# A change to a kernel

A Trainium2 kernel in Tile. Each change is traced through the code before it is run; then its result is given, and at the end why.

## The inputs

From the reference program:

~~~python
D_MODEL = 1024
BATCH = 1
SEQ = 256
DEPTH = 2
CHUNK = 64
MEM_LEN = 256
Q_BLOCK = 128
RMS_EPS = 1e-6
DA_HEADS = 8
DA_QK_DIM = 64
DA_V_DIM = 2 * DA_QK_DIM
DA_QK_WIDTH = DA_HEADS * 2 * DA_QK_DIM
DA_WIDTH = DA_HEADS * DA_V_DIM
POOL_WINDOWS = (2, 4, 8, 16)
POOL_GROUPS = 4
POOL_GROUP_DIM = 128
POOL_WIDTH = POOL_GROUPS * POOL_GROUP_DIM
MEM_HEADS = 4
MEM_HEAD_DIM = 128
MEM_WIDTH = MEM_HEADS * MEM_HEAD_DIM
N_BRANCHES = 3
IN_WIDTH = 2 * DA_QK_WIDTH + DA_WIDTH + POOL_WIDTH + MEM_WIDTH
D_FF_DENSE = 2816
N_EXPERTS = 8
TOP_K = 2
D_FF_EXPERT = 3584
N_DENSE = (DEPTH + 1) // 2
N_MOE = DEPTH // 2
kernel_name = "hybrid_diffattn_pool_memxattn_moe"
_drawn_inputs = setup_inputs
def setup_inputs(seed: int = 0) -> dict:
    key = jax.random.key(seed)
    ks = iter(jax.random.split(key, 40))
    def nrm(shape, scale):
        return jax.random.normal(next(ks), shape, jnp.float32) * scale
    def gain(shape):
        return 1.0 + nrm(shape, 0.1)
    D = D_MODEL
    return {
        "x": nrm((BATCH, SEQ, D), 1.0),
        "mem": nrm((BATCH, MEM_LEN, D), 1.0),
        "norm_mix": gain((DEPTH, D)),
        "norm_mem": gain((DEPTH, D)),
        "norm_ffn": gain((DEPTH, D)),
        "w_in": nrm((DEPTH, D, IN_WIDTH), D ** -0.5),
        "w_gate": nrm((DEPTH, D, N_BRANCHES * D), D ** -0.5),
        "b_gate": nrm((DEPTH, N_BRANCHES * D), 0.1),
        "da_q_norm": gain((DEPTH, 2, DA_QK_DIM)),
        "da_k_norm": gain((DEPTH, 2, DA_QK_DIM)),
        "da_lam_q1": nrm((DEPTH, DA_QK_DIM), 0.1),
        "da_lam_k1": nrm((DEPTH, DA_QK_DIM), 0.1),
        "da_lam_q2": nrm((DEPTH, DA_QK_DIM), 0.1),
        "da_lam_k2": nrm((DEPTH, DA_QK_DIM), 0.1),
        "da_out_norm": gain((DEPTH, DA_V_DIM)),
        "pool_w": nrm((DEPTH, POOL_GROUPS, POOL_GROUP_DIM, POOL_GROUP_DIM), POOL_GROUP_DIM ** -0.5),
        "pool_scale": gain((DEPTH, POOL_WIDTH)),
        "mem_q_norm": gain((DEPTH, MEM_HEAD_DIM)),
        "mem_k_norm": gain((DEPTH, MEM_HEAD_DIM)),
        "w_mem_kv": nrm((DEPTH, D, 2 * MEM_WIDTH), D ** -0.5),
        "w_br_da": nrm((DEPTH, DA_WIDTH, D), DA_WIDTH ** -0.5),
        "w_br_pool": nrm((DEPTH, POOL_WIDTH, D), POOL_WIDTH ** -0.5),
        "w_br_mem": nrm((DEPTH, MEM_WIDTH, D), MEM_WIDTH ** -0.5),
        "w_out": nrm((DEPTH, D, D), D ** -0.5),
        "ffn_w1": nrm((N_DENSE, D, D_FF_DENSE), D ** -0.5),
        "ffn_w3": nrm((N_DENSE, D, D_FF_DENSE), D ** -0.5),
        "ffn_w2": nrm((N_DENSE, D_FF_DENSE, D), D_FF_DENSE ** -0.5),
        "moe_router": nrm((N_MOE, D, N_EXPERTS), D ** -0.5),
        "moe_w1": nrm((N_MOE, N_EXPERTS, D, D_FF_EXPERT), D ** -0.5),
        "moe_w3": nrm((N_MOE, N_EXPERTS, D, D_FF_EXPERT), D ** -0.5),
        "moe_w2": nrm((N_MOE, N_EXPERTS, D_FF_EXPERT, D), D_FF_EXPERT ** -0.5),
    }
def setup_inputs(seed=0):
    import zlib
    import numpy as np
    out = dict(_drawn_inputs(seed))
    spreads = {}
    factors = {'norm_mem': 4.319,
     'mem_q_norm': 3.409,
     'mem_k_norm': 2.996,
     'da_lam_q1': 2.761,
     'da_lam_k1': 4.401,
     'da_lam_q2': 8.0,
     'da_lam_k2': 8.0}
    for name, (base, spread) in spreads.items():
        noise = np.random.default_rng([zlib.crc32(name.encode()), seed]).standard_normal(out[name].shape)
        drawn = base * np.exp(spread * noise) if base else spread * noise
        out[name] = __import__('jax').numpy.asarray(drawn.astype(out[name].dtype))
    for name, factor in factors.items():
        out[name] = (out[name] * factor).astype(out[name].dtype)
    return out
~~~

## The kernel

This version passes the check below. Parts that the changes do not touch are left out, as marked.

~~~python
import math
from collections import deque
from contextlib import ExitStack
import numpy as np
import concourse.bass as bass
import concourse.tile as tile
from concourse import mybir
from concourse._compat import with_exitstack
F32 = mybir.dt.float32
F32R = mybir.dt.float32r
I32 = mybir.dt.int32
BF16 = mybir.dt.bfloat16
AF = mybir.ActivationFunctionType
OP = mybir.AluOpType
AX = mybir.AxisListType
D = 1024
# ... lines 17 to 21 left out
FF = 2816
NE = 8
FE = 3584
STEPS = [(e, c) for e in range(NE) for c in range(FE // 512)]
# ... lines 26 to 33 stand in the diff
         ("da_k_norm", 2), ("da_out_norm", 2), ("mem_q_norm", 2), ("mem_k_norm", 2))
# ... lines 35 to 48 stand in the diff
        for c in range(0, 3072, 1024):
            wide("w_in", l, 0, D, c)
        wide("w_gate", l, 0, D, 1024)
        wide("w_br_pool", l, 0, 512, 0)
        wide("w_gate", l, 0, D, 2048)
        wide("w_br_mem", l, 0, 512, 0)
        wide("w_gate", l, 0, D, 0)
        for t in ("w_br_da", "w_out"):
            for c in range(0, D, 512):
                tall(t, l, 0, D, c)
        if l == 0:
            for c in range(0, FF, 512):
                pair("ffn_w1", "ffn_w3", 0, D, c, min(512, FF - c))
            for c in range(0, D, 512):
                tall("ffn_w2", 0, 0, FF, c)
    where = {}
    for i in range(len(STEPS) + 1):
# ... lines 66 to 81 stand in the diff
    for k in ("moe_router", "moe_w1", "moe_w3", "moe_w2"):
        a[k] = a[k][0]
    units = plan()[0]
# ... lines 85 to 93 stand in the diff
        out[name] = np.ascontiguousarray(t.reshape(2, 128, D).transpose(1, 0, 2))
        out[name + "_t"] = np.ascontiguousarray(t.T.reshape(8, 128, S).transpose(1, 0, 2))
    out["gains"] = np.ascontiguousarray(np.concatenate([a[n].reshape(-1, 128) for n, _ in GAINS]).T)
    out["lam"] = np.ascontiguousarray(np.stack([a["da_lam_" + n] for n in ("q1", "k1", "q2", "k2")], 1))
    out["pool_w"] = np.ascontiguousarray(a["pool_w"].transpose(0, 2, 1, 3))
    out["moe_router"] = np.ascontiguousarray(a["moe_router"].reshape(8, 128, NE).transpose(1, 0, 2))
    out["b_gate"] = np.ascontiguousarray(a["b_gate"])
    i, j = np.arange(128)[:, None], np.arange(256)[None]
    out["ident"] = np.eye(128, dtype=np.float32)
    dist = np.abs(j - i - 128).astype(np.float32)
    dist[:64, 192:] = 1e30
    out["bias"] = np.stack([dist * np.float32(2.0 ** -(h + 1)) for h in range(HEADS)], 1)
    band = np.zeros((128, 4, 272), np.float32)
    for g, wd in enumerate(WINDOWS):
        t = np.arange(144)[None]
        m = (t >= i) & (t < i + wd)
        band[:, g, :144] = np.where(m, np.float32(1.0) / np.minimum(t + 1, wd).astype(np.float32), np.float32(0))
        band[:, g, 144:] = np.where(m[:, :128], np.float32(1.0 / wd), np.float32(0))
        band[:, g, :128] -= np.eye(128, dtype=np.float32)
        band[:, g, 144:] -= np.eye(128, dtype=np.float32)
    out["band"] = band
    return out
# ... lines 116 to 122 stand in the diff
    def src(self, u, c, w):
        return bass.AP(tensor=self.w.tensor, offset=self.w.offset + u // 2 * 128 * 2048 + c,
                       ap=[[2048, 128], [1, w]])
    def widen(self, tags, uses=None):
        for t in tags:
            self.slots[t] = [self.take(t), uses]
            self.free.append(self.slots[t])
    def retire(self, tags):
        for t in tags:
            slot = self.slots.pop(t)
            if slot in self.free:
                self.free.remove(slot)
            slot[1] = 1
    def load(self, most=99):
        while self.loaded < self.total and self.free and most:
            slot = self.free.popleft()
            u, n = self.loaded, 2
            raw = slot[0]()
            ends = {0: (0, 512, 1024, 2048), self.total - 2: (0, 1024, 1536, 2048)}.get(u, (0, 2048))
            for c, e in zip(ends, ends[1:]):
                self.nc.sync.dma_start(raw[:, c:e], self.src(u, c, e - c))
            for i in range(n):
                self.raws[u + i] = (raw[:, i * 1024:(i + 1) * 1024], slot if i == n - 1 else None)
            self.loaded += n
            most -= 1
    def split(self, upto):
        nc = self.nc
        while self.split_ < self.total and self.split_ < upto:
            u = self.split_
            src, slot = self.raws.pop(u)
            pair = self.pairs.popleft()
            self.pairs.append(pair)
            t = pair()
            w = 512 if u in (0, self.total - 1) else 1024
            for c in range(0, 1024, w):
                sl = slice(c, c + w)
                nc.scalar.activation(t[:, 0, sl], src[:, sl], AF.Copy)
# ... lines 160 to 173 stand in the diff
@with_exitstack
def trunk(ctx: ExitStack, tc: tile.TileContext, a, out, stage=99):
    nc = tc.nc
    const = ctx.enter_context(tc.tile_pool(name="const", bufs=1))
    ring = ctx.enter_context(tc.tile_pool(name="ring", bufs=1))
    accp = ctx.enter_context(tc.tile_pool(name="accp", bufs=1, space=bass.MemoryType.PSUM))
    def ap(t, offset, dims):
        return bass.AP(tensor=t.tensor, offset=t.offset + offset, ap=dims)
    work = ctx.enter_context(tc.tile_pool(name="work", bufs=1))
    psd = ctx.enter_context(ExitStack())
    pt = psd.enter_context(tc.tile_pool(name="pt", bufs=1, space=bass.MemoryType.PSUM))
    def tbank(name="tb", shape=(128, 512)):
        return pt.tile(list(shape), F32, tag="t", name=name, bufs=3)
    def obank(name="ob", shape=(128, 512)):
        return pt.tile(list(shape), F32, tag="o", name=name, bufs=1)
    def big(tag):
        return [work.tile([128, 8, 256], F32R, tag=tag + str(i), name="big" + tag) for i in range(2)]
    def own(tag, shape, dt=F32, name=None):
        return work.tile(list(shape), dt, tag=tag, name=name or tag)
    def s4(shape, name="s4"):
        return work.tile(list(shape), F32, tag="S4", name=name, bufs=3)
    def junk():
        return work.tile([128, 512], F32, tag="junk", name="junk", bufs=2)
# ... lines 197 to 203 stand in the diff
    W.widen(("E5", "E7", "bias"), 1)
    W.pairs.extend(lambda i=i: ring.tile([128, 2, 1024], F32R, tag=f"pair{i}", name="pair") for i in range(PAIRB))
    warm = work.tile([128, 512], BF16, tag="junk", name="warm", bufs=2)
    nc.vector.memset(warm, 0.0)
    warmp = obank("warmp")
    for _ in range(WARM):
        nc.tensor.matmul(warmp, warm[:, :128], warm, start=True, stop=True)
    x = const.tile([128, 2, D], F32, name="x")
    cols = const.tile([128, NGAIN], F32, name="cols")
    ident = const.tile([128, 128], F32, name="ident")
    band = own("band", [128, 4, 272])
    lamv = own("bb", [128, DEPTH, 4, 64])
    x0T, mem0T, mem0 = own("E0", [128, 8, S]), own("E1", [128, 8, S]), own("E2", [128, 2, D])
# ... lines 217 to 238 left out
    def col(name, l, i=0):
        r0, per = ncol[name]
        return cols[:, r0 + l * per + i:r0 + l * per + i + 1]
# ... lines 242 to 245 left out
    def const_scalars():
        r0 = ncol["da_q_norm"][0]
        nc.vector.tensor_scalar(qcol, cols[:, r0:r0 + 2], -0.125, None, op0=OP.mult)
        r0 = ncol["mem_q_norm"][0]
# ... lines 250 to 261 left out
    fa, fb = deque(), deque()
    hold = {}
    def pump():
        for f in (fa, fb):
            if f:
                f.popleft()()
# ... lines 268 to 270 left out
    def evac_split(src, hi, lo, c=None):
        if c is None:
            nc.scalar.activation(hi, src, AF.Copy)
            nc.vector.tensor_tensor(lo, src, hi.bitcast(F32), OP.subtract)
        else:
            nc.scalar.activation(hi, src, AF.Copy, scale=c)
            nc.vector.scalar_tensor_tensor(lo, src, c, hi.bitcast(F32), op0=OP.mult, op1=OP.subtract)
    def run(units, stat, accs, ntb=2, after=None, begin=True, end=True, done={}):
        started = set()
        last = {}
        for u, ps in enumerate(units):
            for i, p in enumerate(ps):
                last[p[1]] = (u, i)
        for u, ps in enumerate(units):
            hi, lo = W.next()
            ends = u in (0, len(units) - 1)
            for tb in range(ntb):
                grps = [[p] for p in ps]
                if not ends:
                    grps = [[p for p in ps if p[0] == k] for k in sorted({p[0] for p in ps})]
                for grp in grps:
                    sh, sl = stat(grp[0][0], tb)
                    for n_, (s, w) in enumerate(((sh, hi), (sh, lo), (sl, hi))):
                        for p in grp:
                            k, b, off, n = p
                            nc.tensor.matmul(accs(tb, b)[:, :n], s, w[:, off:off + n],
                                             start=begin and (tb, b) not in started,
                                             stop=end and n_ == 2 and last[b] == (u, ps.index(p)))
                            started.add((tb, b))
            if u in done:
                done[u]()
            if u == len(units) - 1 and after is not None:
                after()
            pump()
    WIDE8 = [[(k, 0, 0, 512), (k, 1, 512, 512)] for k in range(8)]
    WIDE4 = WIDE8[:4]
    def pairs_of(n):
        q = 512 // n
        return [[(k + i, b, (2 * i + b) * n, n) for i in range(q) for b in range(2)] for k in range(0, 8, q)]
    def part(t):
        return t if isinstance(t, list) else [t[:, 0], t[:, 1]]
    def st_of(t):
        t = part(t)
        return lambda k, tb: (t[0][:, k, tb * 128:(tb + 1) * 128], t[1][:, k, tb * 128:(tb + 1) * 128])
    def acc_tile():
        return [accp.tile([128, 512], F32, tag="acc", name="acc", bufs=4) for _ in range(2)]
    def flat(t):
        return t.rearrange("p a b -> p (a b)")
    def run_wide(st, ep, units=WIDE8):
        acc = [acc_tile(), acc_tile()]
        run(units, st_of(st), lambda tb, b: acc[tb][b], 2, lambda: ep(acc))
    def run_tall(stat, nk, ep):
        acc = acc_tile()
        units = [[(k, 0, 0, 512), (k + 1, 0, 512, 512)] for k in range(0, nk, 2)]
        run(units, stat, lambda tb, b: acc[tb], 2, lambda: ep(acc))
    def to_T(src, half, dst, gain, l, whole=False):
# ... lines 327 to 343 left out
        for tb in range(2):
# ... lines 345 to 348 left out
        nc.vector.tensor_scalar(f, f, scale, EPS, op0=OP.mult, op1=OP.add)
# ... lines 350 to 388 left out
        for tb, b, sl in banks():
# ... lines 390 to 395 left out
        pm = own("E3", [128, 2, D])
# ... lines 397 to 445 left out
            mt[qb, hp] = work.tile([128, 2, 2, 128], F32, tag="at", name="mptS", bufs=2)
# ... lines 447 to 479 left out
        bias = hold["bias"]
# ... lines 481 to 529 left out
            at = work.tile([128, 2, 128], F32, tag="at", name="at", bufs=2)
# ... lines 531 to 558 left out
        of = own("of", [128, 2, 8])
# ... lines 560 to 579 left out
        fa.extend([lambda i=i: da_step(i) for i in range(19)])
        fa.extend([da_norm_a, lambda: da_norm_b(0), lambda: da_norm_b(1), lambda: None])
        fa.extend([lambda hp=hp: da_T(hp) for hp in range(4)])
# ... lines 583 to 587 left out
            def ep(acc):
                for tb, b, sl in banks():
                    nc.vector.scalar_tensor_tensor(th[:, tb, sl], acc[tb][b], rx[:, tb:tb + 1], bb[:, sl],
                                                   op0=OP.mult, op1=OP.add)
                for tb in range(2):
                    nc.scalar.activation(th[:, tb], th[:, tb], AF.Tanh, scale=0.5)
# ... lines 594 to 625 left out
        sl = slice(half * 512, (half + 1) * 512)
        for tb in range(2):
# ... lines 628 to 640 left out
    def ffn(rx, h2T, nxt, ready):
        gts = []
        for c in range(6):
            n = min(512, FF - c * 512)
            nb = n // 128
            acc = [acc_tile(), acc_tile()]
            units = pairs_of(n)
            gt = own(f"E{c}", [128, 2, nb, 256], F32R)
            gts.append(gt)
            gs = []
            def ep():
                for tb in range(2):
                    g = s4([128, 512], "g")
                    nc.scalar.activation(g[:, :n], acc[tb][0][:, :n], AF.Silu, scale=rx[:, tb:tb + 1])
                    nc.vector.scalar_tensor_tensor(g[:, :n], acc[tb][1][:, :n], rx[:, tb:tb + 1], g[:, :n],
                                                   op0=OP.mult, op1=OP.mult)
                    gs.append(g)
# ... lines 658 to 674 left out
    def finish(queues, x=x):
        for h in range(2):
            sl = slice(h * 512, (h + 1) * 512)
# ... lines 678 to 683 left out
    rx = [own(f"rx{i}", [128, 2]) for i in range(4)]
# ... lines 685 to 696 left out
    parts = mix(0, hT, rx[0], mT, rm)
# ... lines 698 to 700 left out
        fa.append(lambda half=half: to_T(x, half, hold["h2T"], "norm_ffn", 0))
# ... lines 702 to 716 left out
        fa.append(lambda half=half: to_T(x, half, hold["hT"], "norm_mix", 1))
# ... lines 718 to 723 left out
    parts = mix(1, hold["hT"], rx[2], hold["mT"], rm)
    W.widen(("E0", "E1", "E3"))
    W.widen(("E2",), 1)
    W.widen(("bias",))
    misc = own("band", [128, 1088], name="misc")
    used = [0]
    def ms(shape):
        n = int(np.prod(shape[1:]))
        t = misc[:, used[0]:used[0] + n]
        used[0] += n
        assert used[0] <= 1088
        if len(shape) > 2:
            names = "abcd"[:len(shape) - 1]
            t = t.rearrange(f"p ({' '.join(names)}) -> p {' '.join(names)}", **dict(zip(names, shape[1:])))
        return t
    low = ms([128, 2 * NE, NE])
# ... lines 740 to 747 stand in the diff
    tri = own("tri", [128, 128], BF16)
    nc.vector.tensor_scalar(tri, trif, 0.0, None, op0=OP.is_gt)
    ones = own("ones", [128, 128], BF16)
    nc.vector.memset(ones, 1.0)
    wr = ms([128, 8, NE])
    nc.gpsimd.dma_start(wr, a["moe_router"])
    h2T = [own(t, [128, 8, 256], F32R, name="h2T") for t in ("E6", "E7")]
    lgp = []
    wrs = own("wrs", [128, 2, 8 * NE], F32R)
    evac_split(wr.rearrange("p a b -> p (a b)"), wrs[:, 0], wrs[:, 1])
    def logits(half):
        if half == 0:
            lgp.append(obank("lgp", (128, 256)))
        for k in range(half * 4, half * 4 + 4):
            for i, (a_, b_) in enumerate(((0, 0), (1, 0), (0, 1))):
                nc.tensor.matmul(lgp[0][:NE], wrs[:, a_, k * NE:(k + 1) * NE], h2T[b_][:, k, :],
                                 start=k == 0 and i == 0, stop=k == 7 and i == 2)
    def ready_moe(half):
        fa.append(lambda half=half: (to_T(x, half, h2T, "norm_ffn", 1), logits(half)))
    ss = branch_end(1, *parts, ready_moe, lambda: W.widen(("E4", "E5", "A1", "A0")))
    drain()
    W.widen(("B0", "B1"))
    W.load()
    if stage == 2:
        finish((nc.gpsimd, nc.gpsimd))
        return
    lg = ms([128, 2, NE])
    lgs = work.tile([128, 256], F32, tag="at", name="lgs", bufs=2)
    nc.scalar.activation(lgs[:NE], lgp[0][:NE], AF.Copy)
    lgt = tbank("lgt", (128, 2, NE))
    for tb in range(2):
        nc.tensor.transpose(lgt[:, tb], lgs[:NE, tb * 128:(tb + 1) * 128], ident[:NE, :NE])
    nc.vector.tensor_copy(lg, lgt)
    psd.close()
    pm = ctx.enter_context(tc.tile_pool(name="pm", bufs=1, space=bass.MemoryType.PSUM, reuse_waits="tile"))
    def mbank(name, shape=(128, 512)):
        return pm.tile(list(shape), F32, tag="m", name=name, bufs=2)
    shape = [128, 2, NE, NE]
    beats, equal, rank = ms([128, 2 * NE, NE]), ms([128, 2 * NE, NE]), ms([128, 2 * NE])
# ... lines 787 to 791 left out
    nc.vector.tensor_tensor(equal, equal, low, OP.mult)
    nc.vector.tensor_tensor(beats, beats, equal, OP.add)
    nc.vector.tensor_reduce(rank, beats, axis=AX.X, op=OP.add)
    sel = own("sel", [128, 2, NE], BF16)
    nc.vector.tensor_scalar(sel.rearrange("p t a -> p (t a)"), rank, 2.0, None, op0=OP.is_lt)
    pos = mbank("pos", (128, 3, NE))
# ... lines 798 to 800 left out
    for tb in range(2):
        nc.tensor.matmul(pos[:, 2], ones, sel[:, tb], start=tb == 0, stop=tb == 1)
    place = ms([128, 2, NE])
    nc.vector.scalar_tensor_tensor(place, pos[:, :2], 1.0, sel, op0=OP.add, op1=OP.mult)
# ... lines 805 to 867 stand in the diff
    def b8(t):
        return t[:, :, None].to_broadcast([128, 2, NE])
    for j in range(2):
        nc.vector.tensor_scalar(oh[:, j].rearrange("p t a -> p (t a)"), rank, float(j), None, op0=OP.is_equal)
        nc.vector.tensor_tensor(tmp, oh[:, j], lg, OP.mult)
        nc.vector.tensor_reduce(vm[:, j], tmp, axis=AX.X, op=OP.add)
    nc.vector.tensor_tensor(vm[:, 1], vm[:, 1], vm[:, 0], OP.subtract)
    nc.vector.tensor_tensor(vm[:, 1], vm[:, 1], rx[3], OP.mult)
    nc.scalar.activation(gates[:, 1], vm[:, 1], AF.Exp)
    nc.vector.tensor_scalar(gates[:, 0], gates[:, 1], 1.0, None, op0=OP.add)
    nc.vector.reciprocal(gates[:, 0], gates[:, 0])
    nc.vector.tensor_tensor(gates[:, 1], gates[:, 1], gates[:, 0], OP.mult)
    nc.vector.tensor_tensor(comb, oh[:, 0], b8(gates[:, 0]), OP.mult)
    nc.vector.tensor_tensor(tmp, oh[:, 1], b8(gates[:, 1]), OP.mult)
# ... lines 882 to 1057 stand in the diff
    from concourse.bass_utils import run_bass_kernel_spmd
    nc = bacc.Bacc("TRN2", target_bir_lowering=False, num_devices=1)
    arrays, aps = {}, {}
    for name, v in lay(inputs).items():
        arrays[f"in_{name}_dram"] = v
        aps[name] = nc.dram_tensor(f"in_{name}_dram", v.shape, mybir.dt.from_np(v.dtype), kind="ExternalInput").ap()
    out = nc.dram_tensor("out_0_dram", (1, S, D), F32, kind="ExternalOutput").ap()
# ... lines 1065 to 1068 left out
~~~

## The check

Each version is built for the chip and then run in the instruction-level simulator with its race detector on. The run must end, and the outputs must be finite and agree with the reference within bounds. A version can fail by a data race, a semaphore race, a deadlock, NaN or inf, wrong values, a read of memory that it has not written, or a refusal by the build. The simulator fills memory that was never written with NaN and refuses most reads of bytes that still belong to an earlier tile. Tile gives a tile its slot at its first write; tiles of one tag take their slots in the order in which the code first writes them, while other ready work may be reordered; a deadlock over slots is found when the kernel is built.

## Change 1, to the kernel above

~~~diff
--- before.py
+++ after.py
@@ -26,8 +26,8 @@
 WARM = 12
 RAWB = 4
 PAIRB = 4
-LAST = STEPS[-1]
-UPW = {s: 256 if s == STEPS[0] else 512 for s in STEPS}
+SLOTS = 96
+LANES = np.arange(512).reshape(4, 4, 32)
 def lam_init(layer):
     return 0.8 - 0.6 * math.exp(-0.3 * layer)
 GAINS = (("norm_mix", 16), ("norm_mem", 16), ("norm_ffn", 16), ("pool_scale", 8), ("da_q_norm", 2),
@@ -35,14 +35,20 @@
 NGAIN = sum(n for _, n in GAINS)
 def plan():
     units = []
+    def block(t, m, r, c, n):
+        return (t, m, np.arange(r, r + 128), np.arange(c, c + n))
     def wide(t, m, r0, rows, c0):
-        units.extend([(t, m, r0 + r, c0, 1024)] for r in range(0, rows, 128))
+        units.extend([block(t, m, r0 + r, c0, 1024)] for r in range(0, rows, 128))
     def tall(t, m, r0, rows, c0):
-        units.extend([(t, m, r0 + r, c0, 512), (t, m, r0 + r + 128, c0, 512)] for r in range(0, rows, 256))
+        units.extend([block(t, m, r0 + r, c0, 512), block(t, m, r0 + r + 128, c0, 512)] for r in range(0, rows, 256))
     def pair(t1, t3, m, rows, c0, n):
         step = 512 // n * 128
-        units.extend([(t, m, r + q, c0, n) for q in range(0, step, 128) for t in (t1, t3)]
+        units.extend([block(t, m, r + q, c0, n) for q in range(0, step, 128) for t in (t1, t3)]
                      for r in range(0, rows, step))
+    def lanes(e, parts):
+        per = 512 // sum(len(p) for p in parts)
+        units.extend([(t, e, np.arange(r + q, r + q + 128), p) for q in range(0, per * 128, 128)
+                      for p in parts for t in ("moe_w1", "moe_w3")] for r in range(0, D, per * 128))
     for l in range(DEPTH):
         wide("w_in", l, 0, D, 3072)
         wide("w_mem_kv", l, 0, D, 0)
@@ -66,16 +72,15 @@
         if i < len(STEPS):
             e, c = STEPS[i]
             where["up", e, c] = len(units)
-            for h in range(0, 512, UPW[e, c]):
-                pair("moe_w1", "moe_w3", e, D, c * 512 + h, UPW[e, c])
+            if i == 0:
+                lanes(e, [LANES[:, :2].transpose(1, 0, 2).ravel()])
+                lanes(e, [LANES[j, 2:].ravel() for j in range(4)])
+            else:
+                lanes(e, [c * 512 + LANES[j].ravel() for j in range(4)])
         if i >= 1:
             e, c = STEPS[i - 1]
             where["down", e, c] = len(units)
-            if (e, c) == LAST:
-                for h in range(0, D, 512):
-                    tall("moe_w2", e, c * 512, 512, h)
-            else:
-                wide("moe_w2", e, c * 512, 512, 0)
+            units.extend([("moe_w2", e, c * 512 + LANES[:, q].ravel(), np.arange(D))] for q in range(4))
     return units, where
 def lay(inputs):
     a = {k: np.asarray(v) for k, v in inputs.items()}
@@ -85,9 +90,9 @@
     w = np.empty((len(units) // 2, 128, 2048), np.float32)
     for i, u in enumerate(units):
         at = i % 2 * 1024
-        for name, m, r, c, n in u:
-            w[i // 2, :, at:at + n] = a[name][m, r:r + 128, c:c + n]
-            at += n
+        for name, m, r, c in u:
+            w[i // 2, :, at:at + len(c)] = a[name][m][np.ix_(r, c)]
+            at += len(c)
     out = {"w": w}
     for name in ("x", "mem"):
         t = a[name].reshape(S, D)
@@ -116,7 +121,8 @@
 class Stream:
     def __init__(self, nc, w, take):
         self.nc, self.w, self.take, self.slots = nc, w, take, {}
-        self.total = len(plan()[0])
+        units, where = plan()
+        self.total, self.whole = len(units), where["up", 0, 0] + 4
         self.raws, self.parts = {}, {}
         self.loaded = self.split_ = self.used = 0
         self.free, self.pairs = deque(), deque()
@@ -160,14 +166,19 @@
                 nc.vector.tensor_tensor(t[:, 1, sl], src[:, sl], t[:, 0, sl].bitcast(F32), OP.subtract)
             self.parts[u] = (t[:, 0], t[:, 1])
             self.split_ += 1
-            if slot:
-                if slot[1]:
-                    slot[1] -= 1
-                if slot[1] != 0:
-                    self.free.append(slot)
-                self.load()
+            self.give(slot)
+    def give(self, slot):
+        if slot:
+            if slot[1]:
+                slot[1] -= 1
+            if slot[1] != 0:
+                self.free.append(slot)
+            self.load()
+    def raw(self):
+        self.used += 1
+        return self.raws.pop(self.used - 1)
     def next(self):
-        self.split(self.used + len(self.pairs))
+        self.split(min(self.whole, self.used + len(self.pairs)))
         u = self.used
         self.used += 1
         return self.parts.pop(u)
@@ -197,7 +208,7 @@
     def small(shape, name="sm"):
         return work.tile(list(shape), F32, tag="sm" + "_".join(map(str, shape[1:])), name=name, bufs=4)
     def raw_slot(tag):
-        pool = ring if tag.startswith("raw") else work
+        pool = ring if tag.startswith(("raw", "pair")) else work
         return lambda: pool.tile([128, 2048], F32, tag=tag, name="raw")
     W = Stream(nc, a["w"], raw_slot)
     W.widen([f"raw{i}" for i in range(RAWB)])
@@ -740,8 +751,9 @@
     nc.gpsimd.iota(low, pattern=[[0, 2], [1, NE], [-1, NE]], base=0, channel_multiplier=0,
                    allow_small_or_imprecise_dtypes=True)
     nc.vector.tensor_scalar(low, low, 0.0, None, op0=OP.is_gt)
-    slot = ms([128, 2, 128])
-    nc.gpsimd.iota(slot, pattern=[[128, 2], [1, 128]], base=1, channel_multiplier=0,
+    slot, more = ms([128, SLOTS]), ms([128, 2, 128])
+    nc.gpsimd.iota(slot, pattern=[[1, SLOTS]], base=1, channel_multiplier=0, allow_small_or_imprecise_dtypes=True)
+    nc.gpsimd.iota(more, pattern=[[128, 2], [1, 128]], base=SLOTS + 1, channel_multiplier=0,
                    allow_small_or_imprecise_dtypes=True)
     trif = ms([128, 128])
     nc.gpsimd.iota(trif, pattern=[[1, 128]], base=0, channel_multiplier=-1, allow_small_or_imprecise_dtypes=True)
@@ -805,63 +817,50 @@
     cmax = ms([128, 1])
     nc.vector.tensor_reduce(cmax, pos[:, 2], axis=AX.X, op=OP.max)
     rstd_of(rx[3], ss)
-    state = {}
-    def prep_a(es):
-        g = own("bb", [128, 2, len(es), 128], F32R, name="G")
+    xs = [own(t, [128, 2, D], F32R, name="xs") for t in ("B0", "B1")]
+    for tb in range(2):
+        evac_split(x[:, tb], xs[0][:, tb], xs[1][:, tb], rx[3][:, tb:tb + 1])
+    G, XG, GT = {}, {}, []
+    def prep_g(es):
+        g = own("bb", [128, 2, len(es), SLOTS], F32R, name="G")
         for tb in range(2):
             for j, e in enumerate(es):
-                nc.vector.tensor_scalar(g[:, tb, j], slot[:, 0], place[:, tb, e:e + 1], None, op0=OP.is_equal)
-        for e in es:
-            state[e] = {"g": g}
-    def prep_t(es):
-        gt = work.tile([128, len(es), 2, 128], F32R, tag="at", name="GT", bufs=2)
-        rs = small([128, 2], "rs")
+                nc.vector.tensor_scalar(g[:, tb, j], slot, place[:, tb, e:e + 1], None, op0=OP.is_equal)
         for j, e in enumerate(es):
-            g = [state[e]["g"][:, tb, j].bitcast(F32) for tb in range(2)]
-            t = mbank("gTp", (128, 3, 128))
-            for tb in range(2):
-                nc.tensor.transpose(t[:, tb], g[tb], ident)
-            for tb in range(2):
-                nc.tensor.matmul(t[:, 2, :1], g[tb], rx[3][:, tb:tb + 1], start=tb == 0, stop=tb == 1)
-            nc.scalar.activation(gt[:, j], t[:, :2], AF.Copy)
-            nc.vector.tensor_copy(rs[:, j:j + 1], t[:, 2, :1])
-            state[e]["gt"], state[e]["rs"] = gt[:, j], rs[:, j:j + 1]
-    xs_ = []
-    def halve_x():
-        xs_.extend(own(t, [128, 2, D], F32R, name="xs") for t in ("B1", "A0"))
+            G[e] = g[:, :, j]
+        G[tuple(es)] = g.rearrange("p t a b -> p t (a b)")
+    def prep_t(e):
+        if not GT:
+            GT.append(own("E5", [SLOTS, NE, 2, 128], F32R, name="GT"))
+        t = mbank("gTp", (128, 2, 128))
         for tb in range(2):
-            evac_split(x[:, tb], xs_[0][:, tb], xs_[1][:, tb])
-    def gather(t, k, g):
-        ps = [(p[:, tb, k * 128:(k + 1) * 128], g[:, tb]) for p in xs_ for tb in range(2)] if xs_ else [
-            (x[:, tb, k * 128:(k + 1) * 128], g[:, tb].bitcast(F32)) for tb in range(2)]
-        for i, (s, m) in enumerate(ps):
-            nc.tensor.matmul(t, s, m, start=i == 0, stop=i == len(ps) - 1)
-    def prep_b(es, q):
-        n = len(es)
-        if q == 0:
-            if n == 2:
-                xg = [own(t, [128, 8, 256], F32R, name="xg") for t in ("E6", "E7")]
-            else:
-                xg = part(own("E2" if es[0] == 0 else "E6", [128, 2, 8, 128], F32R, name="xg"))
-            for j, e in enumerate(es):
-                state[e]["xg"] = [t[:, :, j * 128:(j + 1) * 128] for t in xg]
-            state["xg"] = xg
-        g = state[es[0]]["g"].rearrange("p t a b -> p t (a b)")
-        xg = state["xg"]
-        t = mbank("xgp", (128, 4 // n, n * 128))
-        for i in range(4 // n):
-            k = 4 // n * q + i
-            gather(t[:, i], k, g)
-        for i in range(4 // n):
-            k = 4 // n * q + i
-            evac_split(t[:, i], xg[0][:, k], xg[1][:, k], col("norm_ffn", 1, k))
-    def gathers(es):
-        return [lambda q=q: prep_b(es, q) for q in range(2 * len(es))]
-    prep_a([0])
-    g0 = state[0]["g"]
-    for f in gathers([0]):
+            nc.tensor.transpose(t[:SLOTS, tb], G[e][:, tb].bitcast(F32), ident)
+        nc.scalar.activation(GT[0][:, e], t[:SLOTS], AF.Copy)
+    def gather(es, homes):
+        n = len(es) * SLOTS
+        per = 1 if n > 128 else 4
+        each = 8 // len(homes)
+        def part(k0):
+            if k0 == 0:
+                tiles = [own(t, [128, each, n], name="xg") for t in homes]
+                for j, e in enumerate(es):
+                    XG[e] = lambda k, j=j: tiles[k // each][:, k % each, j * SLOTS:(j + 1) * SLOTS]
+                XG[tuple(es)] = lambda k: tiles[k // each][:, k % each]
+            t = mbank("xgp", (128, per, n))
+            for i in range(per):
+                ps = [(p[:, tb, (k0 + i) * 128:(k0 + i + 1) * 128], G[tuple(es)][:, tb]) for p in xs for tb in range(2)]
+                for m, (s, g) in enumerate(ps):
+                    nc.tensor.matmul(t[:, i], s, g, start=m == 0, stop=m == len(ps) - 1)
+            for i in range(per):
+                k = k0 + i
+                if k % 2:
+                    nc.vector.tensor_scalar(XG[tuple(es)](k), t[:, i], col("norm_ffn", 1, k), None, op0=OP.mult)
+                else:
+                    nc.scalar.activation(XG[tuple(es)](k), t[:, i], AF.Copy, scale=col("norm_ffn", 1, k))
+        return [lambda k0=k0: part(k0) for k0 in range(0, 8, per)]
+    prep_g([0])
+    for f in gather([0], ["E2"]):
         f()
-    prep_t([0])
     oh = ms([128, 2, 2, NE])
     vm, gates = ms([128, 2, 2]), ms([128, 2, 2])
     comb, tmp = ms([128, 2, NE]), ms([128, 2, NE])
@@ -882,176 +881,211 @@
     nc.vector.tensor_tensor(comb, comb, tmp, OP.add)
     cint = own("cint", [128, 1], I32)
     nc.vector.tensor_copy(cint, cmax)
+    total = []
+    gts = {}
+    TILES = range(4)
     def scatter(e, ys, tb, j):
         t = mbank("sc")
         for p in range(2):
-            nc.tensor.matmul(t, state[e]["gt"][:, tb], ys[:, p], start=p == 0, stop=p == 1)
+            nc.tensor.matmul(t, GT[0][:, e, tb], ys[p][:, j * 512:(j + 1) * 512], start=p == 0, stop=p == 1)
         if not total:
-            total.append(own("B0", [128, 2, D], name="total"))
-        xs, sl = total[0][:, tb, j * 512:(j + 1) * 512], slice(j * 512, (j + 1) * 512)
-        nc.vector.scalar_tensor_tensor(xs, t, comb[:, tb, e:e + 1], x[:, tb, sl] if e == 0 else xs,
+            total.append(own("A1", [128, 2, D], name="total"))
+        sl = slice(j * 512, (j + 1) * 512)
+        xo = total[0][:, tb, sl]
+        nc.vector.scalar_tensor_tensor(xo, t, comb[:, tb, e:e + 1], x[:, tb, sl] if e == 0 else xo,
                                        op0=OP.mult, op1=OP.add)
-    total = []
-    gts = {}
-    def expert_T(i, g):
-        t = mbank("geT", (128, 4, 128))
-        for j in range(4):
-            nc.tensor.transpose(t[:, j], g[:, j * 128:(j + 1) * 128], ident)
-        gts[i] = work.tile([128, 2, 4, 128], F32R, tag="S4", name="gt", bufs=3)
-        evac_split(t, gts[i][:, 0], gts[i][:, 1])
-    def half_step(h):
-        ntb = 2 - h
-        accs = [acc_tile() for _ in range(ntb)]
-        r = rx[3] if h == 0 else state[0]["rs"]
-        st = st_of(h2T if h == 0 else state[0]["xg"])
+    def new_gt(i):
+        gts[i] = work.tile([128, 3, 4, 32], F32, tag="at", name="gt", bufs=2)
+    def half_all():
+        accs = [acc_tile() for _ in range(2)]
         gs = []
         def ep():
-            for tb in range(ntb):
+            for tb in range(2):
                 g = junk()[:, :256]
-                nc.scalar.activation(g, accs[tb][0][:, :256], AF.Silu, scale=r[:, tb:tb + 1])
-                nc.vector.scalar_tensor_tensor(g, accs[tb][1][:, :256], r[:, tb:tb + 1], g, op0=OP.mult, op1=OP.mult)
+                nc.scalar.activation(g, accs[tb][0][:, :256], AF.Silu, scale=rx[3][:, tb:tb + 1])
+                nc.vector.scalar_tensor_tensor(g, accs[tb][1][:, :256], rx[3][:, tb:tb + 1], g, op0=OP.mult, op1=OP.mult)
                 gs.append(g)
         def sel_T():
-            t = mbank("ge0", (128, 2, 128))
-            for j in range(2):
-                if h:
-                    nc.tensor.transpose(t[:, j], gs[0][:, j * 128:(j + 1) * 128], ident)
-                for tb in range(2 - 2 * h):
-                    nc.tensor.matmul(t[:, j], gs[tb][:, j * 128:(j + 1) * 128], g0[:, tb, 0].bitcast(F32),
+            t = mbank("ge0", (128, 2, SLOTS))
+            for q in range(2):
+                for tb in range(2):
+                    nc.tensor.matmul(t[:, q], gs[tb][:, q * 128:(q + 1) * 128], G[0][:, tb].bitcast(F32),
                                      start=tb == 0, stop=tb == 1)
-            if h == 0:
-                gts[0] = work.tile([128, 2, 4, 128], F32R, tag="S4", name="gt", bufs=3)
-            evac_split(t, gts[0][:, 0, 2 * h:2 * h + 2], gts[0][:, 1, 2 * h:2 * h + 2])
-        run(pairs_of(256), st, lambda tb, b: accs[tb][b], ntb, ep)
+            for q in range(2):
+                nc.scalar.activation(gts[0][:, :, q], t[:, q].rearrange("p (r t) -> p r t", r=3), AF.Copy)
+        run(pairs_of(256), st_of(h2T), lambda tb, b: accs[tb][b], 2, ep)
         fa.append(sel_T)
-    def down(e, c):
-        if (e, c) == LAST:
-            return [[(k, b, 0, 512), (k + 1, b, 512, 512)] for b in range(2) for k in (0, 2)]
-        return WIDE4
-    PAIRS = {0: [1], 1: [2, 3], 3: [4, 5], 5: [6, 7]}
+    def up(i, e, width):
+        n = 2 * width
+        per = 512 // n
+        acc = [accp.tile([128, 512], F32, tag="acc", name="acc", bufs=4) for _ in range(-(-3 // per))]
+        count = 512 // (4 * width)
+        for k0 in range(0, 8, count):
+            w, home = W.raw()
+            for m in range(count):
+                k = k0 + m
+                for r in range(3):
+                    t, c0 = acc[r // per], r % per * n
+                    for j in TILES:
+                        nc.tensor.matmul(t[32 * j:32 * j + 32, c0:c0 + n], XG[e](k)[:, 32 * r:32 * r + 32],
+                                         w[:, (4 * m + j) * n:(4 * m + j + 1) * n],
+                                         start=k == 0 and r % per == 0, stop=k == 7, tile_position=(0, 32 * j))
+            W.give(home)
+            if k0 + count < 8:
+                pump()
+        g = junk()[:, :3 * width].rearrange("p (r h) -> p r h", r=3)
+        for b, t in enumerate(acc):
+            r0, r1 = b * per, min(3, b * per + per)
+            v = t[:, :(r1 - r0) * n].rearrange("p (r b h) -> p r b h", b=2, h=width)
+            nc.scalar.activation(g[:, r0:r1], v[:, :, 0], AF.Silu)
+            nc.vector.tensor_tensor(g[:, r0:r1], v[:, :, 1], g[:, r0:r1], OP.mult)
+        for r in range(3):
+            nc.vector.transpose(gts[i][:, r, 4 - width // 32:].rearrange("p q t -> p (q t)"), g[:, r])
+        pump()
     y = None
+    def down(i, e, first, last):
+        gt = gts.pop(i)
+        for q in range(4):
+            w, home = W.raw()
+            for r in range(3):
+                t, c0 = y[r // 2], r % 2 * 256
+                for j in TILES:
+                    nc.tensor.matmul(t[32 * j:32 * j + 32, c0:c0 + 256], gt[:, r, q], w[:, 256 * j:256 * j + 256],
+                                     start=first and q == 0 and r % 2 == 0, stop=last and q == 3,
+                                     tile_position=(0, 32 * j))
+            W.give(home)
+            if q < 3:
+                pump()
+        if last:
+            yf = work.tile([SLOTS, D], F32, tag="S4", name="yf", bufs=3)
+            yh, yl = (work.tile([SLOTS, D], F32R, tag="S4", name="ys", bufs=3) for _ in range(2))
+            for r in range(3):
+                for j in TILES:
+                    o = yf[32 * r:32 * r + 32, 256 * j:256 * j + 256]
+                    v = y[r // 2][32 * j:32 * j + 32, r % 2 * 256:r % 2 * 256 + 256]
+                    if j % 2:
+                        nc.vector.tensor_copy(o, v)
+                    else:
+                        nc.scalar.activation(o, v, AF.Copy)
+            evac_split(yf, yh, yl)
+            for b in range(2):
+                for tb in range(2):
+                    fb.append(lambda tb=tb, b=b: scatter(e, (yh, yl), tb, b))
+        pump()
+    GROUPS = {0: ([1, 2, 3, 4], ["E6", "E7"]), 4: ([5, 6, 7], ["E2", "A0"])}
     for i in range(len(STEPS) + 1):
         if i == 0:
-            half_step(0)
-            W.widen(("E6",), 1)
-            W.widen(("E7",))
-            half_step(1)
+            new_gt(0)
+            half_all()
+            W.widen([f"pair{j}" for j in range(PAIRB)])
+            W.retire(("A1", "E5", "A0"))
+            W.load()
+            up(0, 0, 64)
         elif i < len(STEPS):
             e, c = STEPS[i]
-            xg, rs = state[e]["xg"], state[e]["rs"]
-            acc = acc_tile()
-            g = junk()
-            def ep():
-                nc.scalar.activation(g, acc[0], AF.Silu, scale=rs)
-                nc.vector.scalar_tensor_tensor(g, acc[1], rs, g, op0=OP.mult, op1=OP.mult)
-                fa.append(lambda i=i, g=g: expert_T(i, g))
-            run(WIDE8, lambda k, tb: (xg[0][:, k], xg[1][:, k]), lambda tb, b: acc[b], 1, ep)
-            if (e, c) == (0, 4):
-                W.retire(("B0",))
-            if (e, c) == (1, 4):
-                W.retire(("E7",))
-            if (e, c) == (3, 1):
-                W.retire(("B1", "A0"))
-            if (e, c) == (3, 4):
-                fb.append(halve_x)
-            if e == 0 and c == 6:
-                W.widen(("E2",))
-            if e in PAIRS and c == 4:
-                fb.extend([lambda es=PAIRS[e]: prep_a(es), lambda es=PAIRS[e]: prep_t(es)])
-            if e in PAIRS and c == 6:
-                fb.extend(gathers(PAIRS[e]))
+            if e in GROUPS and c == 3:
+                es, homes = GROUPS[e]
+                if e == 0:
+                    fb.append(lambda: prep_t(0))
+                fb.append(lambda es=es: prep_g(es))
+                fb.extend([lambda e_=e_: prep_t(e_) for e_ in es])
+                fb.extend(gather(es, homes))
+            new_gt(i)
+            up(i, e, 128)
         if i >= 1:
             e2, c2 = STEPS[i - 1]
-            if i - 1 not in gts:
+            if i == 1:
                 drain()
-            gt = gts.pop(i - 1)
             if c2 == 0:
                 y = [pm.tile([128, 512], F32, tag=f"y{b}", name=f"y{b}", bufs=1) for b in range(2)]
-            done = {}
-            if c2 == FE // 512 - 1:
-                ys = [work.tile([128, 2, 512], F32R, tag="S4", name="ys", bufs=3) for _ in range(2)]
-                def halves(*bs):
-                    for b in bs:
-                        evac_split(y[b], ys[b][:, 0], ys[b][:, 1])
-                    if bs[-1]:
-                        for b in range(2):
-                            for tb in range(2):
-                                fb.append(lambda e2=e2, ys=ys, tb=tb, b=b: scatter(e2, ys[b], tb, b))
-                if (e2, c2) == LAST:
-                    done = {1: lambda: halves(0), 3: lambda: halves(1)}
-                else:
-                    done = {3: lambda: halves(0, 1)}
-            run(down(e2, c2), lambda k, tb: (gt[:, 0, k], gt[:, 1, k]), lambda tb, b: y[b], 1,
-                begin=c2 == 0, end=c2 == FE // 512 - 1, done=done)
+            down(i - 1, e2, c2 == 0, c2 == FE // 512 - 1)
     drain()
     where = plan()[1]
-    def overflow():
-        for e in range(NE):
-            g, gT = (work.tile([128, 2, 128], F32, tag="at", name="go", bufs=2) for _ in range(2))
-            rs = small([128, 2], "rs")
-            t = mbank("goT", (128, 3, 128))
-            for tb in range(2):
-                nc.vector.tensor_scalar(g[:, tb], slot[:, 1], place[:, tb, e:e + 1], None, op0=OP.is_equal)
-                nc.tensor.transpose(t[:, tb], g[:, tb], ident)
-            for tb in range(2):
-                nc.tensor.matmul(t[:, 2, :1], g[:, tb], rx[3][:, tb:tb + 1], start=tb == 0, stop=tb == 1)
-            nc.scalar.activation(gT, t[:, :2], AF.Copy)
-            nc.vector.tensor_copy(rs[:, :1], t[:, 2, :1])
-            xg = own("bb", [128, 8, 128], name="xgo")
-            for q in range(2):
-                t = mbank("xgp", (128, 4, 128))
-                for i in range(4):
-                    k = 4 * q + i
-                    for tb in range(2):
-                        nc.tensor.matmul(t[:, i], x[:, tb, k * 128:(k + 1) * 128], g[:, tb],
-                                         start=tb == 0, stop=tb == 1)
-                for i in range(4):
-                    k = 4 * q + i
-                    nc.scalar.activation(xg[:, k], t[:, i], AF.Copy, scale=col("norm_ffn", 1, k))
-            y = [pm.tile([128, 512], F32, tag=f"y{b}", name=f"yo{b}", bufs=1) for b in range(2)]
-            def weights(what, c, kh):
-                w = own(f"E{6 + kh % 2}", [128, 2, D], name="wo")
-                nc.gpsimd.dma_start(w.rearrange("p a b -> p (a b)"), W.src(where[what, e, c] + 2 * kh, 0, 2048))
-                return w
-            for c in range(FE // 512):
-                acc = acc_tile()
-                n = UPW[e, c]
-                for kh in range(4):
-                    w = weights("up", c, kh)
-                    for i in range(2):
-                        u, per = 2 * kh + i, 8 * n // 512
-                        for k, b, off, _ in pairs_of(n)[u % per]:
-                            c0 = u // per * n
-                            nc.tensor.matmul(acc[b][:, c0:c0 + n], xg[:, k], w[:, i, off:off + n],
-                                             start=k == 0, stop=k == 7)
-                gg = junk()
-                nc.scalar.activation(gg, acc[0], AF.Silu, scale=rs[:, :1])
-                nc.vector.scalar_tensor_tensor(gg, acc[1], rs[:, :1], gg, op0=OP.mult, op1=OP.mult)
-                t = mbank("goT", (128, 4, 128))
-                for i in range(4):
-                    nc.tensor.transpose(t[:, i], gg[:, i * 128:(i + 1) * 128], ident)
-                gs = s4([128, 4, 128], "goS")
-                nc.scalar.activation(gs, t, AF.Copy)
-                for kh in range(2):
-                    w = weights("down", c, kh)
-                    for i in range(2):
-                        for k, b, off, n in down(e, c)[2 * kh + i]:
-                            nc.tensor.matmul(y[b], gs[:, k], w[:, i, off:off + n],
-                                             start=c == 0 and k == 0, stop=c == FE // 512 - 1 and k == 3)
-            ys = own("E7", [128, 2, 512], name="yso")
+    def overflow(e, turn):
+        g, gT = (own(t, [128, 2, 128], name="go") for t in ("E0", "E1"))
+        rs = small([128, 2], "rs")
+        t = mbank("goT", (128, 3, 128))
+        for tb in range(2):
+            nc.vector.tensor_scalar(g[:, tb], more[:, turn], place[:, tb, e:e + 1], None, op0=OP.is_equal)
+            nc.tensor.transpose(t[:, tb], g[:, tb], ident)
+        for tb in range(2):
+            nc.tensor.matmul(t[:, 2, :1], g[:, tb], rx[3][:, tb:tb + 1], start=tb == 0, stop=tb == 1)
+        nc.scalar.activation(gT, t[:, :2], AF.Copy)
+        nc.vector.tensor_copy(rs[:, :1], t[:, 2, :1])
+        xg = own("bb", [128, 8, 128], name="xgo")
+        for q in range(2):
+            t = mbank("xgp", (128, 4, 128))
+            for i in range(4):
+                k = 4 * q + i
+                for tb in range(2):
+                    nc.tensor.matmul(t[:, i], x[:, tb, k * 128:(k + 1) * 128], g[:, tb], start=tb == 0, stop=tb == 1)
+            for i in range(4):
+                k = 4 * q + i
+                nc.scalar.activation(xg[:, k], t[:, i], AF.Copy, scale=col("norm_ffn", 1, k))
+        y = [pm.tile([128, 512], F32, tag=f"y{b}", name=f"yo{b}", bufs=1) for b in range(2)]
+        def weights(what, c, kh):
+            w = own(f"E{6 + kh % 2}", [128, 2, D], name="wo")
+            nc.gpsimd.dma_start(w.rearrange("p a b -> p (a b)"), W.src(where[what, e, c] + 2 * kh, 0, 2048))
+            return w
+        def pieces(u, c):
+            if (e, c) != STEPS[0]:
+                return [(u, lambda w, b: w.rearrange("p (j b h) -> p b j h", j=4, b=2)[:, b], slice(0, 512), 4)]
+            if u < 4:
+                return [(2 * u + m, lambda w, b, m=m: w[:, m * 512 + b * 256:m * 512 + b * 256 + 256], slice(0, 256), 0)
+                        for m in range(2)]
+            return [(2 * (u - 4) + m, lambda w, b, m=m: w[:, m * 512:m * 512 + 512].rearrange(
+                "p (j b h) -> p b j h", j=4, b=2)[:, b], slice(256, 512), 4) for m in range(2)]
+        for c in range(FE // 512):
+            acc = acc_tile()
+            for kh in range(4):
+                w = weights("up", c, kh)
+                for i in range(2):
+                    for k, cut, sl, many in pieces(2 * kh + i, c):
+                        for b in range(2):
+                            o = acc[b][:, sl]
+                            nc.tensor.matmul(o.rearrange("p (j h) -> p j h", j=many) if many else o, xg[:, k],
+                                             cut(w[:, i], b), start=k == 0, stop=k == 7)
+            gg, gp = junk(), junk()
+            nc.scalar.activation(gg, acc[0], AF.Silu, scale=rs[:, :1])
+            parts = [(slice(0, 512), 4, 4, 0)]
+            if (e, c) == STEPS[0]:
+                parts = [(slice(0, 256), 1, 1, 0), (slice(256, 512), 4, 2, 2)]
+            for sl, nj, nq, q0 in parts:
+                def by_q(t):
+                    return t.rearrange("p (j q r) -> p q j r", j=nj, q=nq)
+                n = sl.stop - sl.start
+                o = gp[:, q0 * 128:q0 * 128 + n].rearrange("p (q j r) -> p q j r", j=nj, q=nq)
+                nc.vector.scalar_tensor_tensor(gg[:, sl], acc[1][:, sl], rs[:, :1], gg[:, sl], op0=OP.mult, op1=OP.mult)
+                for q in range(nq):
+                    nc.vector.tensor_copy(o[:, q], by_q(gg[:, sl])[:, q])
+            t = mbank("goT", (128, 4, 128))
+            for i in range(4):
+                nc.tensor.transpose(t[:, i], gp[:, i * 128:(i + 1) * 128], ident)
+            gs = s4([128, 4, 128], "goS")
+            nc.scalar.activation(gs, t, AF.Copy)
+            for kh in range(2):
+                w = weights("down", c, kh)
+                for i in range(2):
+                    k = 2 * kh + i
+                    for b in range(2):
+                        nc.tensor.matmul(y[b], gs[:, k], w[:, i, b * 512:(b + 1) * 512],
+                                         start=c == 0 and k == 0, stop=c == FE // 512 - 1 and k == 3)
+        ys = own("E7", [128, 2, 512], name="yso")
+        for j in range(2):
+            nc.scalar.activation(ys[:, j], y[j], AF.Copy)
+        for tb in range(2):
             for j in range(2):
-                nc.scalar.activation(ys[:, j], y[j], AF.Copy)
-            for tb in range(2):
-                for j in range(2):
-                    t = mbank("sco")
-                    nc.tensor.matmul(t, gT[:, tb], ys[:, j], start=True, stop=True)
-                    xs = total[0][:, tb, j * 512:(j + 1) * 512]
-                    nc.vector.scalar_tensor_tensor(xs, t, comb[:, tb, e:e + 1], xs, op0=OP.mult, op1=OP.add)
+                t = mbank("sco")
+                nc.tensor.matmul(t, gT[:, tb], ys[:, j], start=True, stop=True)
+                xo = total[0][:, tb, j * 512:(j + 1) * 512]
+                nc.vector.scalar_tensor_tensor(xo, t, comb[:, tb, e:e + 1], xo, op0=OP.mult, op1=OP.add)
     eng = (mybir.EngineType.PE, mybir.EngineType.Activation, mybir.EngineType.DVE, mybir.EngineType.Pool)
     most = nc.values_load(cint[0:1, 0:1], engines=eng, min_val=0, max_val=S)
     finish((nc.sync, nc.scalar), total[0])
-    with tc.If(most > 128):
-        overflow()
+    with tc.If(most > SLOTS):
+        for e in range(NE):
+            for turn in range(2):
+                overflow(e, turn)
         finish((nc.gpsimd, nc.gpsimd), total[0])
 def kernel(**inputs):
     import concourse.bacc as bacc
~~~

### Trace

1. The diff, in order.
 - Constants: `LAST` and `UPW` go; `SLOTS = 96` and `LANES` (4,4,32) come.
 - `plan`/`lay`: units carry row and column index arrays; expert units are permuted.
 - `Stream`: `whole`, `give`, `raw`; `next` caps `split` at `whole`.
 - `raw_slot`: tags starting "pair" come from `ring`.
 - `slot`, `more` in `misc` (1088 columns).
 - `prep_g`, `prep_t`, `gather`: tags bb, E5, E2, E6, E7, A0, B0, B1; PSUM tag m.
 - `scatter`, `half_all`, `up`, `down`: PSUM tags acc, y0, y1, m; SBUF tags at, junk, S4, A1.
 - Main loop: `widen` of the pairs, `retire` of A1, E5, A0.
 - `overflow(e, turn)`: tags E0, E1, E6, E7, bb.

2. Plan counts. Step 0, first `lanes`: `LANES[:, :2].transpose(1,0,2).ravel()` has 256 columns, per = 2, so 4 units of [k w1, k w3, k+1 w1, k+1 w3] at 256 each. `pairs_of(256)` has q=2, offsets (2i+b)*256, 4 units: agreement. Second `lanes`: four parts of 64, per = 512//256 = 2, again 4 units; each holds q, then j, then w1/w3 of 64. `up(0,0,64)`: n=128, count=512//256=2, offset (4m+j)*128, four trips. For width 128: per=1, 8 units, n=256, count=1. Down: 4 units of 128 rows by 1024. Totals: 8 up and 4 down per step, so 12·56, even. Dense ones are unchanged.

3. Does `whole` match the use? `where["up",0,0]+4` is the index past the first four step-0 units, which `half_all` takes by `run`→`W.next()`. After it `used == whole` and every part is consumed, since `split` stops at `whole`. `raw()` pops `raws[used-1]`. Units are loaded in pairs; `whole` has to be even for nothing special: a slot is returned with the odd unit through `give` either way. That closes.

4. Does `raws` hold the needed unit when `raw()` runs? `load` runs eagerly in each `give`. At the point of `W.load()` after `widen(pair…)`, free slots are filled. `raw()` for unit u needs loaded > u; the last `give` ends with `self.load()`, and slots in flight number several. When every slot is loaded, the next units lie in them, in order; when a slot is freed it reloads at once. `retire` sets `slot[1]=1` for loaded ones so `give` takes it to 0 and does not refill. `widen` with uses None leaves slot[1] None, skipped. A slot with uses 1 goes to 0. Good.

5. Retire of A1, E5, A0: were all in `slots`? The lambda passed last to `branch_end` widens E4, E5, A1, A0; B0, B1 are widened only after `drain()`. Here is a question: `xs = own("B0"...), own("B1"...)` in the new code is first written before the main loop, while `W.widen(("B0","B1")); W.load()` is printed unchanged earlier, outside the diff. In the old code B1 and A0 were written by `halve_x` after `W.retire(("B1","A0"))`, and B0 by total after `W.retire(("B0",))`. Those lines are now removed and no new retire names B0 or B1. So the stream keeps B0 and B1 as raw slots without limit, and `xs` also takes them with bufs=1.

6. What does that do? `load` calls `slot[0]()`, `raw_slot("B0")`, giving `work.tile([128,2048], F32, tag="B0")` whose first write is the DMA. At `W.load()` after the widen, both slots are filled with units u, provided the stream has units left: expert units are plentiful. `xs[0]` then is first written by `evac_split(x[:, tb], xs[0]...)`, the next tile of the tag; it needs the raw tile's release, hence after the last reader of that raw. That raw's readers are the units' `split` or matmuls in `up`, coming later in program order.

7. Which units stand in B0/B1? At the `W.load()` the stream has loaded a window ahead. Slots: raw0–3, E0, E1, E3, E2, bias, E4, E5, A1, A0 and B0, B1: up to 15 slots, 30 units. `used` is about `up,0,0` when `branch_end` and `drain` end, as all layer-1 trunk units are consumed. `split` may be at most 4 ahead, being limited to `whole`. B0, B1 are appended last to `free`, so they take the newest loaded pairs, some 20 or more units past `whole`−4. Their readers are matmuls in `up`/`down` of steps 1 or 2.

8. Do those readers depend on `xs`? `xs` feeds `gather([0], ["E2"])`, which writes XG[0]; `up(0,0,64)` reads `XG[e](k)` as stationary operand. So the step-0 matmuls need XG[0], which needs `xs` in B0/B1, whose slots are held by raw tiles read by matmuls in steps 1 or 2. Those read XG[0] likewise. XG[0] → xs → B0 release → `up` matmul → XG[0]: a cycle.

9. Could the slots have been used by a different arrangement? Check E2: `W.widen(("E2",), 1)`: one use. `own("E2")` for xg waits on that single raw load. Its raw is read by a unit: E2 was appended early, after E0, E1, E3, before `branch_end`, so it holds a trunk unit, or an early step-0 unit; the passing code used E2 for xg at the same place. bias, E0, E1, E3 are unlimited and not touched before `overflow`. E6/E7 hold h2T and are no longer widened, so the gather of experts 1–4 there waits only for `half_all`.

10. Was anything in the passing code holding B0/B1 otherwise? There the widen of B0 and B1 let the stream use them until `retire` at (0,4) and (3,1). The context line `W.widen(("B0", "B1"))` appears in the kernel listing between hunks of the diff: the hunk at 740 ends near `trif` and the next begins near `cmax`, so the line stays. The block with `drain()` and `W.widen(("B0", "B1"))` lies at about line 770, outside any hunk. So it does persist.

11. Could `W.load()` find no unit or B0/B1 not loaded? `free.popleft` runs while `loaded < total`; total exceeds by hundreds. `most=99`. Both are loaded. The DMA's first write precedes the `xs` write in program order, so tag order is raw first, `xs` second.

12. Could B0's unit be trunk units or among the first four of step 0? `used` after `drain` stands at `up,0,0`; at least raw0–3 alone carry 8 units loaded ahead, split covering 4. With E0, E1, E3, bias, E4, A1, A0 all loaded before, B0 holds units beyond the step-0 twelve; even with only the four raw slots ahead, its unit would be at or past `whole`, thus read by `up(0,…)`, which needs XG[0]. The cycle holds in either case.

13. Remaining places, briefly. `misc`: the sizes of low 128, slot 96, more 256, trif 128, wr 64, lg 16, beats 128, equal 128, rank 16, place 16, cmax 1, oh 32, vm and gates 8, comb and tmp 32 total 1049, under 1088. `up` for width 128: per=2, two accs; `start` at r%2==0 clears the bank's quadrant 32j, and r=1 overwrites there with clear bits. DVE transpose of 32×32 blocks suits `gt[:, r, q]`. Forty-row scatter operands span 96 partitions on both sides.

14. Forecast: the slot cycle on B0/B1 is fixed by written order and is certain on every schedule; the build finds it as a deadlock before any value is computed. The unseen lines do not include the `widen`, which is printed.

Verdict before the run: it deadlocks (chance of passing: 7 in 100).

### Result

The version deadlocked.

~~~text
DeadlockException: Deadlock detected!
Tile raw_6486 (needed by I-6487, InstDMACopy from kernel.py::149) is waiting for a slot of tag 'raw3' of pool 'ring' (bufs=1); all of that tag's slots are held by raw_5827.
Tile raw_6536 (needed by I-6537, InstDMACopy from kernel.py::149) is waiting for a slot of tag 'raw0' of pool 'ring' (bufs=1); all of that tag's slots are held by raw_5859.
Tile raw_6571 (needed by I-6572, InstDMACopy from kernel.py::149) is waiting for a slot of tag 'raw1' of pool 'ring' (bufs=1); all of that tag's slots are held by raw_5911.
Tile raw_6597 (needed by I-6598, InstDMACopy from kernel.py::149) is waiting for a slot of tag 'raw2' of pool 'ring' (bufs=1); all of that tag's slots are held by raw_5943.
Tile raw_6623 (needed by I-6624, InstDMACopy from kernel.py::149) is waiting for a slot of tag 'E0' of pool 'work' (bufs=1); all of that tag's slots are held by raw_5996.
Tile raw_6649 (needed by I-6650, InstDMACopy from kernel.py::149) is waiting for a slot of tag 'E1' of pool 'work' (bufs=1); all of that tag's slots are held by raw_6028.
Tile raw_6685 (needed by I-6686, InstDMACopy from kernel.py::149) is waiting for a slot of tag 'E4' of pool 'work' (bufs=1); all of that tag's slots are held by raw_6099.
Tile raw_6786 (needed by I-6787, InstDMACopy from kernel.py::149) is waiting for a slot of tag 'E3' of pool 'work' (bufs=1); all of that tag's slots are held by raw_6107.
Tile xs_6241 (needed by I-6243, InstActivation from kernel.py::287) is waiting for a slot of tag 'B0' of pool 'work' (bufs=1); all of that tag's slots are held by raw_6202.
Tile G_6908 (needed by I-6909, InstTensorScalarPtr from kernel.py::828) is waiting for a slot of tag 'bb' of pool 'work' (bufs=1); all of that tag's slots are held by G_6247.
Tile raw_6872 (needed by I-6873, InstDMACopy from kernel.py::149) is waiting for a slot of tag 'bias' of pool 'work' (bufs=1); all of that tag's slots are held by raw_6318.
[cut]
~~~

## Why change 1 failed

Another version passed the same check. Against the failing version:

~~~diff
--- before.py
+++ after.py
@@ -778,8 +778,6 @@
         fa.append(lambda half=half: (to_T(x, half, h2T, "norm_ffn", 1), logits(half)))
     ss = branch_end(1, *parts, ready_moe, lambda: W.widen(("E4", "E5", "A1", "A0")))
     drain()
-    W.widen(("B0", "B1"))
-    W.load()
     if stage == 2:
         finish((nc.gpsimd, nc.gpsimd))
         return
@@ -929,7 +927,7 @@
                     for j in TILES:
                         nc.tensor.matmul(t[32 * j:32 * j + 32, c0:c0 + n], XG[e](k)[:, 32 * r:32 * r + 32],
                                          w[:, (4 * m + j) * n:(4 * m + j + 1) * n],
-                                         start=k == 0 and r % per == 0, stop=k == 7, tile_position=(0, 32 * j))
+                                         start=k == 0 and r % per == 0, stop=k == 7, tile_position=(0, 32 * j), skip_group_check=True)
             W.give(home)
             if k0 + count < 8:
                 pump()
@@ -952,7 +950,7 @@
                 for j in TILES:
                     nc.tensor.matmul(t[32 * j:32 * j + 32, c0:c0 + 256], gt[:, r, q], w[:, 256 * j:256 * j + 256],
                                      start=first and q == 0 and r % 2 == 0, stop=last and q == 3,
-                                     tile_position=(0, 32 * j))
+                                     tile_position=(0, 32 * j), skip_group_check=True)
             W.give(home)
             if q < 3:
                 pump()
~~~

The message says `xs_6241` waits for tag `B0`, whose only slot is held by `raw_6202`. The unchanged `W.widen(("B0", "B1"))` and `W.load()` make the stream's raw tiles write both tags before `xs` does. The change then adds `xs = [own(t, [128, 2, D], F32R, name="xs") for t in ("B0", "B1")]`, filled by `evac_split` before the expert loop, while the old `W.retire(("B0",))` and `W.retire(("B1", "A0"))` are gone.

The raw tile frees its slot only after its last reader. With `split` capped at `whole`, units past the first four of step 0 are read raw by the matmuls of `up` and `down`. Those of steps 1 and 2 need `XG[0]` (`down` through `gt`), `gather([0], ["E2"])` makes `XG[0]` from `xs`, and `xs` needs B0: a cycle. Which unit sits in B0 is not printed, so its reader is likely one of those matmuls. The waits for raw slots and for `bb` are likely its consequences.

In the passing kernel the two `retire` calls stopped the stream from refilling these tags before `total` and `halve_x` wrote them.

The deciding rule, one-slot tags granted in written order, comes from the check's text and the message. Hunk 1 removes the `widen` and the `load`, so no printed line hands B0 or B1 to the stream any more; that cures the cycle.

On a chip. The build stops while the instructions are being ordered, so no program exists and nothing reaches a chip.

The trace in hindsight. The forecast was right, by the true cause. Steps 5 to 8 decided it, and the message names the same `xs` and `B0`.

Step 8 is false in "Those read XG[0] likewise": `down` matmuls read `gt[:, r, q]`, made from `XG[0]` by `up`; the cycle stands. Step 12 is false in "the step-0 twelve": 8 up units of step 0 are followed by 8 of step 1 before the 4 down units. Its "thus read by `up(0,…)`" is false too: only the four units from `whole` are, and later ones go to later `up` calls or `down`. Step 13 is false in "Forty-row": `GT` has `SLOTS` = 96 rows.

Step 7's "some 20 or more units" and step 9's unit for E2 are guesses. The result settles only the B0 doubt. The `misc` sum of 1049 recounts correctly for the printed lines.

To carry over. When a change moves a new tile onto a one-slot tag that a prefetch stream also uses, check that the stream has retired or never takes that tag before the tile's first write. Also check whether the held load's readers depend on the new tile.
